# Cross-attention, last head: running six score tiles ahead across PSUM banks 0 to 5, with finer waits on the query evacuation

A Trainium2 kernel in raw Bass, reviewed for correctness before it was run.

## The reference

~~~python
import jax, jax.numpy as jnp
from jax import lax
import numpy as np
D_MODEL = 1024
BATCH = 1
SEQ = 1024
DEPTH = 1
N_MEM = 256
ML_HEADS = 4
ML_DIM = 1024
ML_HEAD_DIM = ML_DIM // ML_HEADS
ML_CHUNK = 128
HG_EXPAND = 128
HG_DIM = 1024
HG_HEADS = HG_DIM // HG_EXPAND
HG_VDIM = HG_DIM // HG_HEADS
HG_CHUNK = 64
X_HEADS = 4
X_HEAD_DIM = D_MODEL // X_HEADS
D_FF = 2816
CONV_W = 3
EPS = 1e-6
IN_SPLITS = (2 * ML_DIM, ML_DIM, ML_DIM, 4 * ML_HEADS,
             HG_DIM, HG_DIM, HG_DIM, HG_DIM, HG_DIM,
             D_MODEL, D_MODEL)
IN_DIM = 4 * ML_DIM + 4 * ML_HEADS + 5 * HG_DIM + 2 * D_MODEL
kernel_name = "hybrid_mlstm_hgrn2_gated_merge_encoder"
def rmsnorm(x, g):
    xf = x.astype(jnp.float32)
    y = xf * lax.rsqrt(jnp.mean(xf * xf, axis=-1, keepdims=True) + EPS)
    return (y * g.astype(jnp.float32)).astype(x.dtype)
def dwconv(x, w, b):
    c = x.shape[-1]
    k = w.shape[0]
    y = lax.conv_general_dilated(x, w[:, None, :].astype(x.dtype), window_strides=(1,),
                                 padding=[(k // 2, k // 2)],
                                 dimension_numbers=('NWC', 'WIO', 'NWC'),
                                 feature_group_count=c)
    return y + b.astype(x.dtype)
def to_heads(t, h):
    b, s, c = t.shape
    return t.reshape(b, s, h, c // h).transpose(0, 2, 1, 3)
def head_rmsnorm(t, g):
    b, h, s, d = t.shape
    t = t.transpose(0, 2, 1, 3)
    y = t * lax.rsqrt(jnp.mean(t * t, axis=-1, keepdims=True) + EPS)
    return y.reshape(b, s, h * d) * g.astype(jnp.float32)
def split_cols(t, sizes):
    out, o = [], 0
    for n in sizes:
        out.append(t[..., o:o + n])
        o += n
    return out
def to_chunks(t, l):
    nc = t.shape[2] // l
    return jnp.moveaxis(t.reshape(t.shape[:2] + (nc, l) + t.shape[3:]), 2, 0)
def from_chunks(t):
    t = jnp.moveaxis(t, 0, 2)
    return t.reshape(t.shape[:2] + (t.shape[2] * t.shape[3],) + t.shape[4:])
def mlstm_scan(q, k, v, log_i, log_f):
    b_, h_, s_, d = q.shape
    l = ML_CHUNK
    causal = jnp.tril(jnp.ones((l, l), dtype=bool))
    def step(carry, inp):
        c_st, n_st, m_st = carry
        qc, kc, vc, ic, fc = inp
        bcum = jnp.cumsum(fc, axis=-1)
        log_d = jnp.where(causal, bcum[..., :, None] - bcum[..., None, :] + ic[..., None, :], -jnp.inf)
        m_inter = bcum + m_st[..., None]
        m_t = jnp.maximum(m_inter, jnp.max(log_d, axis=-1))
        dmat = jnp.exp(log_d - m_t[..., None])
        sc = jnp.einsum('bhtd,bhsd->bhts', qc, kc) * dmat
        w_inter = jnp.exp(m_inter - m_t)
        num = jnp.einsum('bhts,bhsv->bhtv', sc, vc) + w_inter[..., None] * jnp.einsum('bhtk,bhkv->bhtv', qc, c_st)
        den = jnp.sum(sc, axis=-1) + w_inter * jnp.einsum('bhtk,bhk->bht', qc, n_st)
        hc = num / jnp.maximum(jnp.abs(den), jnp.exp(-m_t))[..., None]
        g_end = bcum[..., -1]
        log_w = g_end[..., None] - bcum + ic
        m_new = jnp.maximum(g_end + m_st, jnp.max(log_w, axis=-1))
        wgt = jnp.exp(log_w - m_new[..., None])
        decay = jnp.exp(g_end + m_st - m_new)
        c_new = decay[..., None, None] * c_st + jnp.einsum('bhs,bhsk,bhsv->bhkv', wgt, kc, vc)
        n_new = decay[..., None] * n_st + jnp.einsum('bhs,bhsk->bhk', wgt, kc)
        return (c_new, n_new, m_new), hc
    init = (jnp.zeros((b_, h_, d, d), jnp.float32), jnp.zeros((b_, h_, d), jnp.float32),
            jnp.zeros((b_, h_), jnp.float32))
    xs = (to_chunks(q, l), to_chunks(k, l), to_chunks(v, l), to_chunks(log_i, l), to_chunks(log_f, l))
    _, hs = lax.scan(step, init, xs)
    return from_chunks(hs)
def hgrn2_scan(q, k, v, log_f):
    b_, h_, s_, dk = q.shape
    dv = v.shape[-1]
    l = HG_CHUNK
    causal = jnp.tril(jnp.ones((l, l), dtype=bool))[:, :, None]
    def step(s_st, inp):
        qc, kc, vc, fc = inp
        bcum = jnp.cumsum(fc, axis=-2)
        rel = bcum[:, :, :, None, :] - bcum[:, :, None, :, :]
        dec = jnp.exp(jnp.where(causal, rel, -jnp.inf))
        att = jnp.einsum('bhtk,bhtsk,bhsk->bhts', qc, dec, kc)
        oc = jnp.einsum('bhts,bhsv->bhtv', att, vc) + jnp.einsum('bhtk,bhkv->bhtv', qc * jnp.exp(bcum), s_st)
        b_end = bcum[:, :, -1]
        kd = kc * jnp.exp(b_end[:, :, None] - bcum)
        s_new = jnp.exp(b_end)[..., None] * s_st + jnp.einsum('bhsk,bhsv->bhkv', kd, vc)
        return s_new, oc
    init = jnp.zeros((b_, h_, dk, dv), jnp.float32)
    xs = (to_chunks(q, l), to_chunks(k, l), to_chunks(v, l), to_chunks(log_f, l))
    _, os_ = lax.scan(step, init, xs)
    return from_chunks(os_)
def flip(t):
    return jnp.flip(t, axis=2)
def setup_inputs(seed: int = 0) -> dict:
    key = jax.random.key(seed)
    ks = jax.random.split(key, 26)
    f32 = jnp.float32
    def nrm(k, shape, scale):
        return jax.random.normal(k, shape, f32) * scale
    def gain(k, shape):
        return 1.0 + 0.02 * jax.random.normal(k, shape, f32)
    fbias_mask = jnp.array([0.0, 1.0, 0.0, 1.0], f32)[:, None]
    ml_gate_b = (fbias_mask * jnp.linspace(3.0, 6.0, ML_HEADS, dtype=f32)[None, :])[None] \
        + nrm(ks[6], (DEPTH, 4, ML_HEADS), 0.1)
    return {
        "x": nrm(ks[0], (BATCH, SEQ, D_MODEL), 1.0),
        "mem": nrm(ks[1], (BATCH, N_MEM, D_MODEL), 1.0),
        "norm_mix_g": gain(ks[2], (DEPTH, D_MODEL)),
        "w_in": nrm(ks[3], (DEPTH, D_MODEL, IN_DIM), D_MODEL ** -0.5),
        "ml_conv_w": nrm(ks[4], (DEPTH, CONV_W, 2 * ML_DIM), CONV_W ** -0.5),
        "ml_conv_b": nrm(ks[5], (DEPTH, 2 * ML_DIM), 0.02),
        "ml_gate_b": ml_gate_b,
        "ml_norm_g": gain(ks[7], (DEPTH, ML_DIM)),
        "hg_lb": nrm(ks[8], (2, DEPTH + 1, HG_DIM), 0.1),
        "hg_norm_g": gain(ks[9], (DEPTH, HG_DIM)),
        "w_branch_m": nrm(ks[10], (DEPTH, ML_DIM, D_MODEL), ML_DIM ** -0.5),
        "w_branch_h": nrm(ks[11], (DEPTH, HG_DIM, D_MODEL), HG_DIM ** -0.5),
        "w_out": nrm(ks[12], (DEPTH, D_MODEL, D_MODEL), D_MODEL ** -0.5),
        "norm_x_g": gain(ks[13], (DEPTH, D_MODEL)),
        "norm_mem_g": gain(ks[14], (DEPTH, D_MODEL)),
        "w_q_x": nrm(ks[15], (DEPTH, D_MODEL, D_MODEL), D_MODEL ** -0.5),
        "w_kv_x": nrm(ks[16], (DEPTH, D_MODEL, 2 * D_MODEL), D_MODEL ** -0.5),
        "w_o_x": nrm(ks[17], (DEPTH, D_MODEL, D_MODEL), D_MODEL ** -0.5),
        "norm_ffn_g": gain(ks[18], (DEPTH, D_MODEL)),
        "w_up": nrm(ks[19], (DEPTH, D_MODEL, 2 * D_FF), D_MODEL ** -0.5),
        "ffn_conv_w": nrm(ks[20], (DEPTH, CONV_W, D_FF), CONV_W ** -0.5),
        "ffn_conv_b": nrm(ks[21], (DEPTH, D_FF), 0.02),
        "w_down": nrm(ks[22], (DEPTH, D_FF, D_MODEL), D_FF ** -0.5),
        "norm_final_g": gain(ks[23], (D_MODEL,)),
    }
def reference(x, mem, norm_mix_g, w_in, ml_conv_w, ml_conv_b, ml_gate_b, ml_norm_g, hg_lb,
              hg_norm_g, w_branch_m, w_branch_h, w_out, norm_x_g, norm_mem_g, w_q_x, w_kv_x,
              w_o_x, norm_ffn_g, w_up, ffn_conv_w, ffn_conv_b, w_down, norm_final_g):
    f32 = jnp.float32
    dt = x.dtype
    bsz, seq, _ = x.shape
    lb_all = jnp.cumsum(jax.nn.softmax(hg_lb.astype(f32), axis=1), axis=1)
    for l in range(DEPTH):
        z = rmsnorm(x, norm_mix_g[l])
        proj = z @ w_in[l]
        (ml_qk, ml_v, ml_o, ml_g, hg_q, hg_ff, hg_fb, hg_i, hg_g,
         gate_m, gate_h) = split_cols(proj, IN_SPLITS)
        qk = jax.nn.silu(dwconv(ml_qk, ml_conv_w[l], ml_conv_b[l]))
        q_m = to_heads(qk[..., :ML_DIM], ML_HEADS).astype(f32)
        k_m = to_heads(qk[..., ML_DIM:], ML_HEADS).astype(f32) * (ML_HEAD_DIM ** -0.5)
        v_m = to_heads(ml_v, ML_HEADS).astype(f32)
        gates = (ml_g.reshape(bsz, seq, 4, ML_HEADS) + ml_gate_b[l].astype(dt)).astype(f32)
        gates = gates.transpose(2, 0, 3, 1)
        h_fwd = mlstm_scan(q_m, k_m, v_m, gates[0], jax.nn.log_sigmoid(gates[1]))
        h_bwd = flip(mlstm_scan(flip(q_m), flip(k_m), flip(v_m), flip(gates[2]),
                                flip(jax.nn.log_sigmoid(gates[3]))))
        y_m = (head_rmsnorm(h_fwd + h_bwd, ml_norm_g[l]) * jax.nn.sigmoid(ml_o.astype(f32))).astype(dt)
        lb = lb_all[:, l].reshape(2, HG_HEADS, 1, HG_EXPAND)
        q_h = to_heads(jax.nn.silu(hg_q), HG_HEADS).astype(f32)
        v_h = to_heads(hg_i, HG_HEADS).astype(f32)
        f_fwd = lb[0] + (1.0 - lb[0]) * jax.nn.sigmoid(to_heads(hg_ff, HG_HEADS).astype(f32))
        f_bwd = lb[1] + (1.0 - lb[1]) * jax.nn.sigmoid(to_heads(hg_fb, HG_HEADS).astype(f32))
        o_fwd = hgrn2_scan(q_h, 1.0 - f_fwd, v_h, jnp.log(f_fwd))
        o_bwd = flip(hgrn2_scan(flip(q_h), flip(1.0 - f_bwd), flip(v_h), flip(jnp.log(f_bwd))))
        y_h = (head_rmsnorm(o_fwd + o_bwd, hg_norm_g[l]) * jax.nn.silu(hg_g.astype(f32))).astype(dt)
        merged = jax.nn.sigmoid(gate_m) * (y_m @ w_branch_m[l]) + jax.nn.sigmoid(gate_h) * (y_h @ w_branch_h[l])
        x = x + merged @ w_out[l]
        u = rmsnorm(x, norm_x_g[l])
        mn = rmsnorm(mem, norm_mem_g[l])
        q_x = (u @ w_q_x[l]).reshape(bsz, seq, X_HEADS, X_HEAD_DIM)
        kv = (mn @ w_kv_x[l]).reshape(bsz, N_MEM, 2, X_HEADS, X_HEAD_DIM)
        scores = jnp.einsum('bshd,bmhd->bhsm', q_x.astype(f32), kv[:, :, 0].astype(f32)) * (X_HEAD_DIM ** -0.5)
        probs = jax.nn.softmax(scores, axis=-1).astype(dt)
        att = jnp.einsum('bhsm,bmhd->bshd', probs, kv[:, :, 1]).reshape(bsz, seq, D_MODEL)
        x = x + att @ w_o_x[l]
        u = rmsnorm(x, norm_ffn_g[l])
        up = u @ w_up[l]
        a = dwconv(up[..., :D_FF], ffn_conv_w[l], ffn_conv_b[l])
        x = x + (jax.nn.gelu(a) * up[..., D_FF:]) @ w_down[l]
    return rmsnorm(x, norm_final_g)
_drawn_inputs = setup_inputs
def setup_inputs(seed=0):
    import zlib
    import numpy as np
    out = dict(_drawn_inputs(seed))
    spreads = {}
    factors = {'norm_mix_g': 3.933,
     'ml_conv_b': 64.0,
     'ml_norm_g': 21.671,
     'hg_lb': 8.0,
     'hg_norm_g': 8.0,
     'norm_x_g': 8.0,
     'norm_mem_g': 8.0,
     'norm_ffn_g': 14.424,
     'ffn_conv_b': 19.316,
     'norm_final_g': 8.441}
    for name, (base, spread) in spreads.items():
        noise = np.random.default_rng([zlib.crc32(name.encode()), seed]).standard_normal(out[name].shape)
        drawn = base * np.exp(spread * noise) if base else spread * noise
        out[name] = __import__('jax').numpy.asarray(drawn.astype(out[name].dtype))
    for name, factor in factors.items():
        out[name] = (out[name] * factor).astype(out[name].dtype)
    return out
~~~

## The kernel before

This version passed the check below.

Parts that the change does not touch are left out, as marked.

~~~python
from contextlib import ExitStack
import concourse.bass as bass
from concourse import mybir
ALU = mybir.AluOpType
ACT = mybir.ActivationFunctionType
F32 = mybir.dt.float32
F32R = mybir.dt.float32r
U8 = mybir.dt.uint8
AX_X = mybir.AxisListType.X
P = 128
D = 1024
T = 1024
M = 256
KT = D // P
NT = T // P
HALF = T // 2
BC = 256
FF = 2816
EPS = 1e-6
ML_HEADS, HG_HEADS, X_HEADS = 4, 8, 4
XN = 6
LEVELS = 7
ROWS = 36
BWD = 32
GATE_COL = 4096
HG_T_COL, HG_N_COL, MERGE_COL = 4112, 7184, 9232
class Blk:
# ... lines 28 to 30 left out
    def ahead(self, k):
        return Blk(self.base + k, self.i, self.step)
    def count(self, k=0):
        return self.i * self.step + (self.base + 1 + k) if self.step else self.base + 1 + k
    def slot_dmas(self):
        c = 16 * (self.base // 2 + 1)
        return self.i * (8 * self.step) + c if self.step else c
    def unit(self, u, k=0):
        c = FIRST_UNITS + 4 * (self.base - k - KV - 1) + u + 1
        return self.i * (4 * self.step) + c if self.step else c
KV = 8
FIRST_UNITS = KV + 2
B_HGT = KV + 1
B_HGN = B_HGT + 12
B_ML = B_HGN + 8
B_GATE = B_ML + 16
B_BRANCH = B_GATE + 8
B_OUT = B_BRANCH + 8
B_Q = B_OUT + 4
B_O = B_Q + 4
B_FF = B_O + 4
NFF = FF // BC
FF_TURNS = (NFF - 3) // 2
class Group:
    def __init__(self, g, i=None):
        self.g, self.i = g, i
    def times(self, m, c=0):
        c += m * self.g
        return c if self.i is None else self.i * (2 * m) + c
    def block(self, n):
        return Blk(n) if self.i is None else Blk(n, self.i, 6)
    def up(self, half, offset=0):
        g = self.g + offset
        return self.block(B_FF + (half if g == 0 else 3 * g - 1 + half))
    def down(self, before):
        return self.block(B_FF + 3 * self.g + (2 if before == 0 else 1))
    def unit(self, half, u, offset=0):
        return self.times(8, FIRST_UNITS + 4 * (B_FF - KV - 1 + half) + 8 * offset + u + 1)
class Line:
    def __init__(self, eng, sem):
        self.eng, self.sem, self.n = eng, sem, 0
    def __call__(self, ins):
        self.n += 1
        ins.then_inc(self.sem, 1)
        self.eng.wait_ge(self.sem, self.n)
    def free(self, ins):
        self.n += 1
        ins.then_inc(self.sem, 1)
    def restart(self):
        self.eng.sem_clear(self.sem)
        self.n = 0
def signal(eng, ins, sem, value):
    ins.then_inc(sem, 1)
    eng.wait_ge(sem, value)
def view(t, off, *dims):
    a = t[:]
    return bass.AP(a.tensor, off, [list(a.ap[0])] + [list(d) for d in dims])
def at(i, n):
    return slice(i, i + n) if isinstance(i, int) else bass.ds(i, n)
def half_view(t, h, n=T):
    return view(t, h * n // 2, [n + n // 2 - h * n, 2], [1, n // 2])
def half_chunks(t, h):
    return view(t, h * HALF, [T + HALF - h * T, 2], [P, NT // 2], [1, P])
def score_bank(r):
    return 4 + r % 2
def prob_bank(r):
    return 6 + r % 2
def level_tot(l):
    return sum(2 * (T >> k) for k in range(1, l))
def build(nc, A, out):
    x, mem = A["x"][0], A["mem"][0]
    w_in = A["w_in"][0].rearrange("(k p) n -> p k n", p=P)
    def wk(name):
        return A[name][0].rearrange("(k p) n -> p k n", p=P)
    with ExitStack() as ctx:
        def sb(name, shape, dt=F32, c=ctx):
            return c.enter_context(nc.sbuf_tensor(name, shape, dt))
        def sem(name):
            return ctx.enter_context(nc.semaphore(name))
        def dram(name, shape):
            return nc.dram_tensor(name, shape, F32, kind="Internal").ap()
        gT = dram("gate_rows", [16, T])
        rowsD = dram("decay_rows", [2, ROWS, T])
        hT = dram("hg_T", [3072, T])
        hN = dram("hg_N", [T, 2048])
        mT = dram("ml_T", [2048, T])
        mN = dram("ml_N", [T, 2048])
        mgT = dram("merge_gates_T", [2048, T])
        yT_d = dram("branch_T", [2048, T])
        mergedT = dram("merged_T", [D, T])
        x2_d = dram("x_after_mix", [T, D])
        x3_d = dram("x_after_attention", [T, D])
        attT_d = dram("attended_T", [D, T])
        kxT_d = dram("mem_keys_T", [D, M])
        vx_d = dram("mem_values", [M, D])
        ident = sb("ident", [P, P])
        lmask = sb("lmask", [P, LEVELS, P], U8)
        cmask = sb("cmask", [P, 2, P])
        ones = sb("ones", [P, P])
        sel8 = sb("sel8", [ROWS, 8])
        gate_bias = sb("gate_bias", [ROWS, 2])
        lb = sb("lb", [P, 2, HG_HEADS])
        lb_rest = sb("lb_rest", [P, 2, HG_HEADS])
        lb_h = sb("lb_h", [P, 2, 2])
        colT = sb("colT", [P, 200])
        lb_raw = colT[:, 0:32].rearrange("p (d l h) -> p d l h", d=2, l=2)
        hg_g, ml_g, mcb = colT[:, 32:40], colT[:, 40:48], colT[:, 48:64]
        mcw = colT[:, 64:112].rearrange("p (w k) -> p w k", w=3)
        fcb = colT[:, 112:134]
        fcw = colT[:, 134:200].rearrange("p (w k) -> p w k", w=3)
# ... lines 141 to 162 left out
        def norm_bufs(tag, c):
            return dict(xt=sb("xt" + tag, [P, 4, D], F32, c), xn=sb("xn" + tag, [P, 2, D], F32, c),
                        junk=sb("junk" + tag, [P, D], F32, c), gb=sb("gb" + tag, [P, 2, D], F32, c))
        with ExitStack() as c:
# ... lines 167 to 179 left out
        with ExitStack() as c:
# ... lines 181 to 183 left out
            Y = sb("Y", [P, 2, T], F32, c)
            tot = sb("tot", [P, 2 * (T - NT)], F32, c)
            X = sb("X", [P, 2, T], F32, c)
# ... lines 187 to 193 left out
        with ExitStack() as c:
# ... lines 195 to 206 left out
            C = sb("C", [P, 2, 2, BC + 1], F32, c)
# ... lines 208 to 218 left out
        with ExitStack() as c:
            acc = sb("acc", [P, NT, D], F32, c)
            with ExitStack() as c1:
                kx = sb("kx", [P, 8, M], F32, c1)
                vx = sb("vx", [P, 2, D], F32, c1)
                with ExitStack() as c2:
                    PT = sb("PT", [P, 2, T], F32, c2)
# ... lines 226 to 237 left out
        ps = ctx.enter_context(nc.psum_tensor("ps", [P, 8, 512], F32))
        psw = ps[:, :, :].rearrange("p b n -> p (b n)")
        const_ld, param_ld, g2_ld, ones_done, col_tr, col_ready, col_done, w_ld0 = [
            sem(n) for n in ("const_ld", "param_ld", "g2_ld", "ones_done", "col_tr", "col_ready", "col_done", "w_ld0")]
        w_ld1, w_hi, w_lo, unit_done, ev_done, st0, st1, kv_st0 = [
            sem(n) for n in ("w_ld1", "w_hi", "w_lo", "unit_done", "ev_done", "st0", "st1", "kv_st0")]
        kv_st1, id_ld, g_ld, n_sq, n_rs, n_mul, n_tr = [
            sem(n) for n in ("kv_st1", "id_ld", "g_ld", "n_sq", "n_rs", "n_mul", "n_tr")]
# ... lines 246 to 265 left out
        gt_ld1, gt_sig, br_done, br_st0, br_st1, kx_ld, a_sc, a_mx = [
            sem(n) for n in ("gt_ld1", "gt_sig", "br_done", "br_st0", "br_st1", "kx_ld", "a_sc", "a_mx")]
        a_exp, a_nrm, a_tr, a_pt, a_att, a_ev, a_st, acc_ld = [
            sem(n) for n in ("a_exp", "a_nrm", "a_tr", "a_pt", "a_att", "a_ev", "a_st", "acc_ld")]
        f_conv, f_gelu, f_mul, f_hi, f_lo, f_dn, f_acc, fin_sq = [
            sem(n) for n in ("f_conv", "f_gelu", "f_mul", "f_hi", "f_lo", "f_dn", "f_acc", "fin_sq")]
# ... lines 272 to 285 left out
        def _(sp):
            def weights(b, src):
                if b.step or b.base >= 2:
                    sp.wait_ge(w_lo, b.count(-2))
                sp.dma_start(w4[:, b.slot], src).then_inc(w_ld[b.slot], 16)
# ... lines 291 to 327 left out
            for j in range(4):
                weights(Blk(B_BRANCH + 2 * j), wbh[:, :, j * BC:(j + 1) * BC])
                weights(Blk(B_BRANCH + 2 * j + 1), wbm[:, :, j * BC:(j + 1) * BC])
                if j == 0:
                    sp.wait_ge(h_st, 128)
                    sp.wait_ge(unit_done, Blk(B_GATE + 7).unit(3))
                    for n, (k, w) in enumerate(((2, 1), (3, 1), (4, 2), (6, 2), (0, 2))):
                        src = yT_d[D + k * P:D + (k + w) * P, :].rearrange("(k p) t -> p k t", p=P)
                        sp.dma_start(a_raw[:, k:k + w], src).then_inc(ya_ld[min(n, 3)], 16)
            for b0, name in ((B_OUT, "w_out"), (B_Q, "w_q_x"), (B_O, "w_o_x")):
                for j in range(4):
                    if b0 == B_O and j == 2:
                        sp.wait_ge(unit_done, Blk(B_Q + 3).unit(3))
                        for n in range(3):
                            if n != 1:
# ... lines 343 to 369 left out
        def _(pool):
# ... lines 371 to 422 left out
            def ml_cols(j, k):
                return at(j * BC + k * D if isinstance(j, int) else pool.snap(j * BC + k * D), BC)
            def load_mq(j):
                pool.dma_start(mq[:], mT[ml_cols(j, 0), :].rearrange("(k p) t -> p k t", p=P)).then_inc(m_q_ld, 16)
# ... lines 427 to 435 left out
            def hg_pool(h, last):
                line.restart()
                if not last:
                    pool.wait_ge(h_init, h + 1)
                    load_q(h + 1)
# ... lines 441 to 461 left out
                signal(pool, pool.tensor_tensor(rstd[:, 1], rstd[:, 1], negh[:].to_broadcast([P, 8]), ALU.pow), h_rs, h + 1)
                if not last:
                    pool.wait_ge(h_o, h + 1)
                    load_v(h + 1)
# ... lines 466 to 487 left out
            def ml_pool(j, first, last=False):
# ... lines 489 to 491 left out
                for s in range(NT):
# ... lines 493 to 508 left out
                    if s == 0:
                        if not first:
                            pool.wait_ge(m_st, j * 16)
                        pool.dma_start(mo[:], mN[:, ml_cols(j, 1)].rearrange("(c p) n -> p c n", p=P)).then_inc(m_o_ld, 16)
                        if not last:
                            pool.wait_ge(m_sc, j + 1)
                            load_mk(j + 1)
                        else:
                            pool.wait_ge(m_sc, ML_HEADS)
                            pool.wait_ge(h_st, 128)
                            pool.dma_start(mk[:], yT_d[D:D + BC, :].rearrange("(k p) t -> p k t", p=P)).then_inc(y_ld, 16)
                    if s == NT // 2 and not last:
                        pool.wait_ge(m_in, j * NT + NT // 2)
                        load_rows(Em, 0, j + 1, 0, m_e_ld[0])
# ... lines 523 to 558 left out
            for c in range(2):
                pool.wait_ge(br_st[c], 48)
            pool.wait_ge(unit_done, Blk(B_BRANCH + 6).unit(3))
            operand_loads(a_raw, mergedT, range(KT - 2), a_ld)
            pool.wait_ge(unit_done, Blk(B_BRANCH + 7).unit(3))
            for j in range(4):
                pool.dma_start(acc[:, :, j * BC:(j + 1) * BC], x[:, j * BC:(j + 1) * BC].rearrange("(t p) n -> p t n", p=P)) \
# ... lines 566 to 570 left out
            for t in range(NT):
                norm_rs(10 + t)
            pool.wait_ge(a_pt, 8 * X_HEADS)
            pool.wait_ge(op_lo, 4 * KT)
            pool.dma_start(na["gb"][:], A["norm_ffn_g"].to_broadcast([P, D])).then_inc(g2_ld, 16)
# ... lines 576 to 584 left out
        def _(act):
            line = Line(act, act_line)
            def split_hi(b, sem=None, value=None):
# ... lines 588 to 590 left out
                elif b.step or b.base >= KV + 3:
                    act.wait_ge(unit_done, b.ahead(-2).unit(3))
                elif b.base >= 2:
                    act.wait_ge(unit_done, FIRST_UNITS if b.base == KV + 2 else b.base - 1)
                signal(act, act.activation(whi[:, b.slot], w4[:, b.slot], ACT.Copy), w_hi, b.count())
            def unit_out(b, u):
                act.wait_ge(unit_done, b.unit(u))
                signal(act, act.activation(ev[:, u], ps[:, u], ACT.Copy), ev_done, b.unit(u))
            def norm_sq(w, bufs):
# ... lines 600 to 793 left out
            def ml_act(j, step, last=False):
# ... lines 795 to 798 left out
                def gate_unit(k):
                    blk, u = b[k // 4], k % 4
                    c = u // 2
                    if u % 2 == 0:
                        act.wait_ge(st[c], j * 32 + 16 * (29 - c + k // 4))
                    act.wait_ge(unit_done, blk.unit(u))
                    signal(act, act.activation(ev[:, u], ps[:, u % 2], ACT.Copy), ev_done, blk.unit(u))
                    if u % 2:
# ... lines 807 to 904 left out
            for j in range(X_HEADS):
# ... lines 906 to 928 left out
                for u in range(4) if j < X_HEADS - 1 else ():
                    act.wait_ge(a_sc, 8 * j + 8)
                    unit_out(Blk(B_Q + j + 1), u)
                if j and j < X_HEADS - 1:
                    act.wait_ge(a_st, 16 * j)
                for d in range(2):
                    act.wait_ge(a_att, 2 * j + 1 + d)
                    attended = psw[:, 2048 + d * D:2048 + (d + 1) * D]
                    if j < X_HEADS - 1:
                        signal(act, act.activation(atS[:, d], attended, ACT.Copy), a_ev, 2 * j + 1 + d)
                    else:
                        signal(act, act.activation(a_hi[:, KT - 2 + d], attended, ACT.Copy), op_hi, 4 * KT - 1 + d)
                if j < X_HEADS - 1:
                    act.dma_start(attT_d[j * BC:(j + 1) * BC, :].rearrange("(d p) t -> p d t", p=P), atS[:]).then_inc(a_st, 16)
            for n in range(4):
                split_hi(Blk(B_O + n + 1))
            norm_act(18)
            def split_down(g, before):
                split_hi(g.down(before), unit_done, g.unit(before == 0, 3))
            def split_up(g, half, offset=0):
                n = g.g + offset
                if half == 0:
                    split_hi(g.up(0, offset), unit_done, g.unit(n != 1, 3, offset - 1))
                elif n < 2:
                    split_hi(g.up(1, offset), unit_done, g.unit(1, 3, offset - 1))
                else:
                    split_hi(g.up(1, offset), f_dn, g.times(16, 16 * (offset - 1)))
            def ff_act(g, last=False):
                split_up(g, 1)
                for half in range(2):
# ... lines 959 to 962 left out
                    for u in range(4):
                        act.wait_ge(unit_done, g.unit(half, u))
                        if half:
                            act.wait_ge(f_conv, g.times(2, 1 + u // 2))
                        elif g.g:
                            act.wait_ge(f_mul, g.times(1))
                        else:
                            act.wait_ge(a_sc, 8 * X_HEADS)
                        signal(act, act.activation(ev[:, u], ps[:, u], ACT.Copy), ev_done, g.unit(half, u))
                    if half == 0:
                        act.wait_ge(f_conv, g.times(2, 2))
# ... lines 974 to 978 left out
                act.wait_ge(f_mul, g.times(1, 1))
                if g.g and not last:
                    act.wait_ge(f_dn, g.times(16))
                signal(act, act.activation((z_hi if last else h_hi)[:], ga[:], ACT.Copy), f_hi, g.times(1, 1))
# ... lines 983 to 1000 left out
        def _(dve):
# ... lines 1002 to 1040 left out
            for k in range(4):
# ... lines 1042 to 1049 left out
                if k == 1:
                    dve.wait_ge(grow_act, 1)
                    line(dve.scalar_tensor_tensor(gf[:], gf[:], 0.0, gw[:, 1], ALU.min, ALU.subtract))
                    F_, B_ = slice(0, 4), slice(BWD, BWD + 4)
# ... lines 1054 to 1080 left out
            def conv(x_, y_, w_, k):
                if k == 0:
                    return dve.tensor_scalar(y_[:, 0:T], x_[:, 0:T], w_[1], w_[3], ALU.mult, ALU.add)
                if k == 1:
                    return dve.scalar_tensor_tensor(y_[:, 1:T], x_[:, 0:T - 1], w_[0], y_[:, 1:T], ALU.mult, ALU.add)
                return dve.scalar_tensor_tensor(y_[:, 0:T - 1], x_[:, 1:T], w_[2], y_[:, 0:T - 1], ALU.mult, ALU.add)
            lvl = lambda l: (fkd, 0) if l == 0 else (tot, level_tot(l))
            def hg_start(h):
# ... lines 1089 to 1115 left out
            def hg_dve(h, step, last=False):
# ... lines 1117 to 1139 left out
                def qk_conv(c, k):
                    if k == 0:
                        dve.wait_ge(ev_done, bT.unit(2 * c + 1))
                        if c or step:
                            dve.wait_ge(conv_st, h * 32 + 16 * c)
                    ins = conv(ev[:].rearrange("p u n -> p (u n)")[:, c * T:(c + 1) * T], cv, [cw[:, c, i:i + 1] for i in range(4)], k)
# ... lines 1146 to 1165 left out
                U = lambda d, c: psw[:, 2048 + d * D + c * P:2048 + d * D + (c + 1) * P]
# ... lines 1167 to 1170 left out
                for k in range(1, NT - 1):
# ... lines 1172 to 1176 left out
                    else:
                        signal(dve, ins, h_s, h + 1)
                if not last:
                    hg_start(h + 1)
                else:
# ... lines 1182 to 1189 left out
                for c in range(NT):
# ... lines 1191 to 1194 left out
                    else:
                        signal(dve, ins, h_y, h + 1)
                if not last:
                    key_sums(h + 1)
            hg_start(0)
# ... lines 1200 to 1212 left out
            def ml_dve(j, step, last=False):
                line.restart()
                b = [Blk(B_GATE, j, step), Blk(B_GATE + 1, j, step)]
                for h in range(2):
                    decayed_scores(j, h)
                if not step:
                    dve.wait_ge(h_st, 128)
                for s in range(NT):
# ... lines 1221 to 1249 left out
                    if s == 1:
# ... lines 1251 to 1254 left out
                        line(dve.tensor_copy(gcol[:], ml_g[:, at(f2, 2)]))
                    if s == NT // 2 and not last:
                        input_cols(j + 1)
                        decay_args(j + 1, 0)
                    if s == 5:
                        split_lo(b[1].ahead(1))
                if not last:
                    head_cols(j + 1)
                    decay_args(j + 1, 1)
# ... lines 1264 to 1285 left out
            for n in range(8):
# ... lines 1287 to 1293 left out
                for c in range(2):
                    dve.wait_ge(gt_sig, q + 1)
                    dve.wait_ge(ev_done, Blk(B_BRANCH + n).unit(2 * c + 1))
                    e = ev[:, 2 * c:2 * c + 2].rearrange("p u n -> p (u n)")
                    if n % 2 == 0:
# ... lines 1299 to 1309 left out
            def natural_add(b0, q0):
                w0 = 10 + NT * (q0 // 16)
                def tile(t):
                    norm_lo(w0 + t, t, a_hi, a_lo)
                for n in range(4):
                    split_lo(Blk(b0 + n + 1))
                    if q0 == 0:
                        dve.wait_ge(x_ld[n], 16)
                    for u in range(4):
                        dve.wait_ge(unit_done, Blk(b0 + n).unit(u))
                        a = acc[:, 2 * u:2 * u + 2, n * BC:(n + 1) * BC]
                        dve.tensor_tensor(a, a, ps[:, u].rearrange("p (j n) -> p j n", n=BC), ALU.add).then_inc(res_add, 1)
                        dve.wait_ge(res_add, q0 + 4 * n + u + 1)
                        dve.sem_inc(ev_done, 1)
                        if n == 3 and u == 0:
                            norm_mul(w0, na)
                            norm_mul(w0 + 1, na)
                        elif n == 3 and u == 1:
                            tile(0)
                            norm_mul(w0 + 2, na)
                            norm_mul(w0 + 3, na)
                            tile(1)
                        elif n == 3 and u == 2:
                            tile(2)
                            norm_mul(w0 + 4, na)
                            tile(3)
                            norm_mul(w0 + 5, na)
                for t in range(4, NT):
                    tile(t)
                    if t + 2 < NT:
                        norm_mul(w0 + t + 2, na)
            natural_add(B_OUT, 0)
            for j in range(X_HEADS):
                if j == 0:
                    split_lo(Blk(B_Q + 1))
                for t in range(NT + 1):
                    r = 8 * j + t
                    if t < NT:
                        dve.wait_ge(a_sc, r + 1)
                        line(dve.reduce_max(mx[:, r % 3, 0:1], ps[:, score_bank(r), 0:M], AX_X))
                        signal(dve, dve.tensor_scalar(mx[:, r % 3, 1:2], mx[:, r % 3, 0:1], -BC ** -0.5, None, ALU.mult), a_mx, r + 1)
                    if t >= 1:
                        k = (r - 1) % 3
                        dve.wait_ge(a_exp, r)
                        line(dve.reciprocal(mx[:, k, 2:3], mx[:, k, 2:3]))
                        signal(dve, dve.tensor_scalar(pr[:, k], pr[:, k], mx[:, k, 2:3], None, ALU.mult), a_nrm, r)
                    if j == X_HEADS - 1 and t >= 3:
                        operand_lo(3 * KT + t - 3, a_hi, a_lo, a_raw)
                    if j < X_HEADS - 1 and t == NT // 2:
                        split_lo(Blk(B_Q + j + 2))
            for d in range(2):
                dve.wait_ge(op_hi, 4 * KT - 1 + d)
                signal(dve, dve.tensor_tensor(a_lo[:, KT - 2 + d], psw[:, 2048 + d * D:2048 + (d + 1) * D], a_hi[:, KT - 2 + d],
                                              ALU.subtract), op_lo, 4 * KT - 1 + d)
            natural_add(B_O, 16)
            def down_adds(g, before, ks=range(16)):
                for k in ks:
                    dve.wait_ge(f_dn, g.times(16, k + 1 - 16 * before))
                    a = acc[:, k // 2, (k % 2) * HALF:(k % 2 + 1) * HALF]
                    signal(dve, dve.tensor_tensor(a, a, ps[:, 4 + k % 4], ALU.add), f_acc, g.times(16, k + 1 - 16 * before))
            def ff_dve(g, last=False):
                f = g.times(2)
                f = f if isinstance(f, int) else dve.snap(f)
                line.free(dve.tensor_copy(cw[:, :, 0:3].rearrange("p c w -> p w c"), fcw[:, :, at(f, 2)]))
                line(dve.tensor_copy(cw[:, :, 3:4].rearrange("p c w -> p (c w)"), fcb[:, at(f, 2)]))
                split_lo(g.up(1))
                if g.g:
                    dve.wait_ge(f_hi, g.times(1))
                for c in range(2):
                    dve.wait_ge(ev_done, g.unit(0, 2 * c + 1))
                    for k in range(3):
                        ins = conv(ev[:].rearrange("p u n -> p (u n)")[:, c * T:(c + 1) * T], ga[:, c], [cw[:, c, i:i + 1] for i in range(4)], k)
                        if k < 2:
                            line(ins)
                        else:
                            signal(dve, ins, f_conv, g.times(2, c + 1))
                split_lo(g.down(1) if g.g else g.up(0, 1))
                dve.wait_ge(f_gelu, g.times(1, 1))
                dve.wait_ge(ev_done, g.unit(1, 3))
                signal(dve, dve.tensor_tensor(ga[:].rearrange("p c t -> p (c t)"), ga[:].rearrange("p c t -> p (c t)"),
                                              ev[:].rearrange("p u n -> p (u n)"), ALU.mult), f_mul, g.times(1, 1))
                if g.g:
                    split_lo(g.down(0) if last else g.up(0, 1))
                    down_adds(g, 1, range(4 if last else 16))
                dve.wait_ge(f_hi, g.times(1, 1))
                low, high = (z_lo, z_hi) if last else (h_lo, h_hi)
                signal(dve, dve.tensor_tensor(low[:], ga[:], high[:], ALU.subtract), f_lo, g.times(1, 1))
                if last:
                    down_adds(g, 1, range(4, 16))
            def final(t):
                dve.wait_ge(fin_rs, t + 1)
                signal(dve, dve.scalar_tensor_tensor(acc[:, t], acc[:, t], rstd[:, 1, t:t + 1], gfin[:], ALU.mult, ALU.mult), fin_mul, t + 1)
            ff_dve(Group(0))
            ff_dve(Group(1))
# ... lines 1404 to 1416 left out
        def _(pe):
            def wait_bank(b, u):
                if b.base == B_HGT and not b.step:
                    pe.wait_ge(ev_done, FIRST_UNITS)
                else:
                    pe.wait_ge(ev_done, b.unit(u, 1))
            W = (whi, wlo)
            def half_T(b, u, part, op, done=1):
# ... lines 1425 to 1449 left out
            def half_N(b, u, part, op, o0=None, ks=range(KT)):
# ... lines 1451 to 1455 left out
                for k in ks:
                    if o0 is not None and u == part == 0:
                        pe.wait_ge(op_lo, o0 + k + 1)
                    for q, (sw, mw) in enumerate(((0, 0), (0, 1), (1, 0))):
# ... lines 1460 to 1478 left out
            def kv(n):
# ... lines 1480 to 1482 left out
                if n >= 2:
                    pe.wait_ge(ev_done, n - 1)
                for c in range(2):
                    for k in range(KT):
# ... lines 1487 to 1503 left out
            pe.wait_ge(w_lo, KV + 1)
            pe.wait_ge(ev_done, KV)
            pe.wait_ge(col_ready, 1)
            for u in range(2):
# ... lines 1508 to 1617 left out
            def ml_pe(j, step, last=False):
                b = [Blk(B_GATE, j, step), Blk(B_GATE + 1, j, step)]
                fill = iter([(b[k], u, p) for k in range(2) for u in range(4) for p in range(2)])
                def dense():
                    b_, u, part = next(fill)
                    c, t = u // 2, u % 2
                    if part == 0:
                        pe.wait_ge(ev_done, b_.unit(u - 2))
                        if u == 0:
                            pe.wait_ge(w_lo, b_.count())
# ... lines 1628 to 1631 left out
                    if part:
                        ins.then_inc(unit_done, 1)
                if not step:
                    ml_keys(0)
                    dense()
                    ml_scores(0)
                    dense()
                    pe.wait_ge(ev_done, b[0].unit(-1))
                    pe.wait_ge(m_one, 1)
                pe.wait_ge(m_v_ld, j * 16 + 16)
                for s in range(NT):
# ... lines 1643 to 1659 left out
                    if s < NT - 1:
# ... lines 1661 to 1667 left out
                        dense()
                if not last:
                    ml_keys(j + 1)
                    dense()
# ... lines 1672 to 1682 left out
            def branch_first(b):
# ... lines 1684 to 1686 left out
                for k in range(KT):
# ... lines 1688 to 1692 left out
                    for u in (2, 3, 0, 1) if k == 0 else range(4):
                        if k == u == 0:
                            pe.wait_ge(ev_done, b.unit(-1))
                        c, t = u // 2, u % 2
                        for q, (sw, mw) in enumerate(((0, 0), (0, 1), (1, 0))):
# ... lines 1698 to 1702 left out
                        ins.then_inc(y_rd, 1)
            branch_first(Blk(B_BRANCH))
            first_T(Blk(B_BRANCH + 1), opB, KT)
            for n in range(2, 8):
                whole(half_T, Blk(B_BRANCH + n), opB if n % 2 else opA)
            def natural(b0, o0, w0, done):
                for ks in done:
                    for u in range(4):
                        half_N(Blk(b0), u, 0, opA, o0, ks)
                for u in range(4):
                    half_N(Blk(b0), u, 1, opA)
                for n in range(1, 4):
                    for u in range(4):
                        for part in range(2):
                            half_N(Blk(b0 + n), u, part, opA)
                            if n == 3 and (u, part) >= (1, 1):
                                norm_tr(w0 + 2 * u + part - 3, na)
            natural(B_OUT, 2 * KT, 10, (range(KT - 2), range(KT - 2, KT)))
            for j in range(X_HEADS):
                b = Blk(B_Q + j)
                if j == 0:
                    pe.wait_ge(n_lo, 14)
                    pe.wait_ge(w_lo, b.count())
                    for u in (0, 2, 1, 3):
                        if u == 1:
                            pe.wait_ge(n_lo, 18)
                        for part in range(2):
                            half_T(b, u, part, opA, (1, 2, 0, 1)[u])
                            if u == 0 or (u, part) == (2, 0):
                                norm_tr(15 + part + u, na)
                    pe.wait_ge(kx_ld, 32)
                last = j == X_HEADS - 1
                fill = iter([(Blk(B_Q + j + 1), u, p) for u in range(4) for p in range(2)])
                def dense(t):
                    if not last:
                        half_T(*next(fill), opA)
                    elif t >= NT:
                        for u in range(4):
                            half_N(Blk(B_O), u, 0, opA, 3 * KT, range(4, 5))
                    elif t >= NT // 2:
                        ks = range(0, 2) if t < NT // 2 + 2 else range(2, 4)
                        for u in (0, 1) if t % 2 == 0 else (2, 3):
                            half_N(Blk(B_O), u, 0, opA, 3 * KT, ks)
                def scores(t):
                    r = NT * j + t
                    if t == 0:
                        pe.wait_ge(ev_done, b.unit(3))
                        if j:
                            pe.wait_ge(a_ev, 2 * j - 1)
                    if r >= 2:
                        pe.wait_ge(a_exp, r - 1)
                    for k in range(2):
                        ins = pe.matmul(ps[:, score_bank(r), 0:M], ev[:].rearrange("p u n -> p (u n)")[:, k * T + t * P:k * T + (t + 1) * P],
                                        kx[:, 2 * j + k], start=k == 0, stop=k == 1)
                    ins.then_inc(a_sc, 1)
                for t in range(2):
                    scores(t)
                for t in range(NT):
                    r = NT * j + t
                    if t < NT - 1 or last:
                        dense(t)
                    pe.wait_ge(a_nrm, r + 1)
                    if t >= 2:
                        pe.wait_ge(a_pt, r - 1)
                    elif j and t == 0:
                        pe.wait_ge(a_ev, 2 * j)
                    for c in range(2):
                        ins = pe.transpose(ps[:, prob_bank(r), c * P:(c + 1) * P], pr[:, r % 3, c * P:(c + 1) * P], ident[:])
                    ins.then_inc(a_tr, 1)
                    if t + 2 < NT:
                        scores(t + 2)
                dense(NT)
                pe.wait_ge(a_pt, NT * j + NT)
                for d in range(2):
                    for t in range(2):
                        for c in range(2):
                            ins = pe.matmul(ps[:, 4 + 2 * d + t], vx[:, c, j * BC + d * P:j * BC + (d + 1) * P],
                                            PT[:, c, t * HALF:(t + 1) * HALF], start=c == 0, stop=c == 1)
                    ins.then_inc(a_att, 1)
            natural(B_O, 3 * KT, 18, [range(k, k + 1) for k in range(KT - 3, KT)])
            wd = [w_[:, :, :, :].rearrange("p s k n -> p s (k n)").rearrange("p s (k n) -> p s k n", k=2) for w_ in W]
            HH = (h_hi, h_lo)
            def ff_up(g, half):
                b = g.up(half)
                pe.wait_ge(w_lo, b.count())
                first = g.g == half == 0
                for u in (0, 2, 1, 3) if first else range(4):
                    if first:
                        pe.wait_ge(n_lo, 26 if u % 2 else 22)
                    pe.wait_ge(ev_done, g.unit(half, u - 4))
                    for k in range(KT):
                        if first and k == 4 and u % 2 == 0:
                            norm_tr(23 + u, na)
                        for q, (sw, mw) in enumerate(((0, 0), (0, 1), (1, 0))):
                            ins = pe.matmul(ps[:, u], W[sw][:, b.slot, k, (u // 2) * P:(u // 2 + 1) * P],
                                            opA[mw][:, k, (u % 2) * HALF:(u % 2 + 1) * HALF], start=k == 0 and q == 0, stop=k == KT - 1 and q == 2)
                    if not (first and u == 2):
                        ins.then_inc(unit_done, 2 if first and u == 1 else 1)
                    if first and u == 0:
                        norm_tr(24, na)
            def ff_down(g, before):
                b = g.down(before)
                hid = HH if before else (z_hi, z_lo)
                pe.wait_ge(w_lo, b.count())
                pe.wait_ge(f_lo, g.times(1, 1 - before))
                for m in range(16):
                    t, nh = m // 2, m % 2
                    if g.g > before or m >= 4:
                        pe.wait_ge(f_acc, g.times(16, m - 3 - 16 * before))
                    for k in range(2):
                        for q, (sw, mw) in enumerate(((0, 0), (0, 1), (1, 0))):
                            ins = pe.matmul(ps[:, 4 + m % 4], hid[sw][:, k, t * P:(t + 1) * P], wd[mw][:, b.slot, k, nh * HALF:(nh + 1) * HALF],
                                            start=k == 0 and q == 0, stop=k == 1 and q == 2)
                    ins.then_inc(f_dn, 1)
            def ff_pe(g):
# ... lines 1818 to 1828 left out
_INS = ["x", "mem", "norm_mix_g", "w_in", "ml_conv_w", "ml_conv_b", "ml_gate_b", "ml_norm_g", "hg_lb", "hg_norm_g",
        "w_branch_m", "w_branch_h", "w_out", "norm_x_g", "norm_mem_g", "w_q_x", "w_kv_x", "w_o_x", "norm_ffn_g",
        "w_up", "ffn_conv_w", "ffn_conv_b", "w_down", "norm_final_g"]
def _constants(np):
# ... lines 1833 to 1845 left out
    dirsel[:4, 0] = dirsel[BWD:, 1] = 1.0
    return {"c_dirsel": dirsel, "c_ident": np.eye(P, dtype=np.float32), "c_lmask": level.astype(np.float32),
            "c_cmask": causal.astype(np.float32), "c_reset": reset, "c_onehot": onehot, "c_sel8": sel8}
def kernel(**inputs):
# ... lines 1850 to 1855 left out
    aps = {n: nc.dram_tensor(f"in_{n}", a.shape, mybir.dt.from_np(a.dtype), kind="ExternalInput").ap()
           for n, a in arrays.items()}
    out = nc.dram_tensor("out_x", (1, T, D), F32, kind="ExternalOutput").ap()
    build(nc, aps, out)
    r = _run(nc, [{f"in_{n}": a for n, a in arrays.items()}], core_ids=[0])
    return r.results[0]["out_x"]
~~~

## The change

In the last attention head there is no next query projection to interleave, so banks 0 to 3 stand free once its queries are in SBUF. The change issues the first six score tiles back to back into banks 0 to 5 and leaves tiles 6 and 7 on the alternating pair 4 and 5. It also lets score tiles start on the first sequence half before the last query unit has been copied out, and asks for the previous head's attended copy only when bank 4 is first needed. The low split of the next weights moves one tile later on the Vector engine.

~~~diff
--- before.py
+++ after.py
@@ -91,9 +91,9 @@
     return view(t, h * n // 2, [n + n // 2 - h * n, 2], [1, n // 2])
 def half_chunks(t, h):
     return view(t, h * HALF, [T + HALF - h * T, 2], [P, NT // 2], [1, P])
 def score_bank(r):
-    return 4 + r % 2
+    return 4 + r % 2 if r < NT * (X_HEADS - 1) or r % NT > 5 else r % NT
 def prob_bank(r):
     return 6 + r % 2
 def level_tot(l):
     return sum(2 * (T >> k) for k in range(1, l))
@@ -1354,9 +1354,9 @@
                         line(dve.reciprocal(mx[:, k, 2:3], mx[:, k, 2:3]))
                         signal(dve, dve.tensor_scalar(pr[:, k], pr[:, k], mx[:, k, 2:3], None, ALU.mult), a_nrm, r)
                     if j == X_HEADS - 1 and t >= 3:
                         operand_lo(3 * KT + t - 3, a_hi, a_lo, a_raw)
-                    if j < X_HEADS - 1 and t == NT // 2:
+                    if j < X_HEADS - 1 and t == NT // 2 + 1:
                         split_lo(Blk(B_Q + j + 2))
             for d in range(2):
                 dve.wait_ge(op_hi, 4 * KT - 1 + d)
                 signal(dve, dve.tensor_tensor(a_lo[:, KT - 2 + d], psw[:, 2048 + d * D:2048 + (d + 1) * D], a_hi[:, KT - 2 + d],
@@ -1744,19 +1744,20 @@
                         for u in (0, 1) if t % 2 == 0 else (2, 3):
                             half_N(Blk(B_O), u, 0, opA, 3 * KT, ks)
                 def scores(t):
                     r = NT * j + t
-                    if t == 0:
-                        pe.wait_ge(ev_done, b.unit(3))
-                        if j:
-                            pe.wait_ge(a_ev, 2 * j - 1)
-                    if r >= 2:
+                    if t in (0, NT // 2):
+                        pe.wait_ge(ev_done, b.unit(3 if t else 2))
+                    if j and t == (4 if last else 0):
+                        pe.wait_ge(a_ev, 2 * j - 1)
+                    if r >= 2 and not (last and t < 6):
                         pe.wait_ge(a_exp, r - 1)
                     for k in range(2):
                         ins = pe.matmul(ps[:, score_bank(r), 0:M], ev[:].rearrange("p u n -> p (u n)")[:, k * T + t * P:k * T + (t + 1) * P],
                                         kx[:, 2 * j + k], start=k == 0, stop=k == 1)
                     ins.then_inc(a_sc, 1)
-                for t in range(2):
+                lead = 6 if last else 2
+                for t in range(lead):
                     scores(t)
                 for t in range(NT):
                     r = NT * j + t
                     if t < NT - 1 or last:
@@ -1768,9 +1769,9 @@
                         pe.wait_ge(a_ev, 2 * j)
                     for c in range(2):
                         ins = pe.transpose(ps[:, prob_bank(r), c * P:(c + 1) * P], pr[:, r % 3, c * P:(c + 1) * P], ident[:])
                     ins.then_inc(a_tr, 1)
-                    if t + 2 < NT:
+                    if t + 2 in range(lead, NT):
                         scores(t + 2)
                 dense(NT)
                 pe.wait_ge(a_pt, NT * j + NT)
                 for d in range(2):
~~~

## The check

The check is the build for the chip, then a run in the instruction-level simulator with its race detector on. The run must end, and the outputs must be finite and agree with the reference within bounds. The ways it can end:

A. it passes
B. a data race: two accesses to the same memory (SBUF, PSUM or DRAM) that nothing orders, a PSUM bank conflict among them
C. a semaphore race: a wait that different increments can meet, or an increment or clear that is not ordered with a wait and can change what the wait sees
D. deadlock or hang: instructions wait on each other for ever, whether the build finds the cycle, the simulator stops, or the run times out
E. NaN or inf turns up in an output or on the way
F. wrong values: finite, but they differ from the reference by more than the check allows
G. a read of memory that was never written or still holds another tile's data, or an access out of bounds
H. the build refuses the kernel: no space, an operand or instruction that the hardware rules do not allow, or a check of the builder such as low-precision accumulation
I. the chip stops the program with an error

## The review, before the run

**Bank map.** `score_bank(r)` returns `r % NT` for r = 24..29, so tiles 0..5 of the last head use banks 0..5. Tiles 6 and 7 return to 4 and 5. Banks 0..3 previously held the query projection Blk(B_Q + 3), which ACT empties with `act.activation(ev[:, u], ps[:, u], ACT.Copy)`. Each early score tile therefore has two needs: its queries in `ev`, and its own bank empty.

**Queries in ev.** Tile t reads `k*T + t*P`. That is units 0 and 2 for t < 4, and units 1 and 3 for t >= 4. ACT evacuates in the order 0, 1, 2, 3. Waiting for `unit(2)` at t = 0 and `unit(3)` at t = 4 is enough for the data.

**Banks 0..3 (least trust).** B_Q is 65, so the last query block is 68 and `unit(u)` = 10 + 4*59 + u + 1 = 247 + u. At t = 0 PE waits for ev_done >= 249, so units 0, 1 and 2 are out and banks 0, 1 and 2 are free.

Tile 3 (r = 27) writes `ps[:, 3, 0:M]`. Bank 3 is released only by unit 3, at ev_done = 250, and PE does not wait for that until t = 4, one tile too late. At t = 3 none of the three conditions in `scores` fires: t is not 0 or 4, the `a_ev` wait is at 4, and `not (last and t < 6)` skips `a_exp`.

Other paths that might supply the order:
- The old `a_ev >= 2*j - 1` wait at t = 0 covered it, because ACT signals a_ev 5 after all four `unit_out` calls. For the last head that wait has moved to t = 4.
- PE's earlier wait for `a_pt` 24 does not help. The DVE code shown has no PT copy and GpSimd cannot read PSUM, so ACT signals it, in lines that precede the `unit_out` loop.
- The attended matmuls signal ACT (`a_att`) and bring nothing back to PE.
- The last `dense(NT)` of head 2 produces unit 3. It does not wait for that unit's copy.

So ACT's read of bank 3 and PE's write of bank 3 are unordered. The attended matmuls probably give ACT time to finish, but that is timing and not an edge. The Trainium skill's PSUM page requires two engines on one bank and quadrant to be kept apart by semaphore.

**Banks 4 and 5.** Tile 4 waits for a_ev 5, so the attended d = 0 copy is out. Tiles 6 and 7 wait for a_exp 29 and 30, which cover r = 28 and 29. Safe.

**Output projection into banks 0..3.** `dense(4)` comes after PE waited for a_nrm 28. That implies exp of r = 27 and every maximum before it. Safe.

**Prob banks 6 and 7.** `a_ev >= 2*j` at t = 0 and the `a_pt` waits are unchanged. Safe.

**pr and mx slots.** Three slots each. DVE's order protects `mx`. For `pr`, exp of r = 27 used to follow the transpose of r = 24 through the order of scores on PE, and the lead of six removes that edge. Safety now rests on ACT's `a_tr` wait before its PT copy, in lines not shown. This is a second, weaker suspicion of the same kind.

**Counts.** `t + 2 in range(lead, NT)` gives tiles 6 and 7 for the last head and 2..7 otherwise. a_sc still reaches 32.

**Deadlock.** a_ev 5 needs head 2's attended matmuls, already issued. Moving `split_lo` from t = 4 to t = 5 still precedes its use in the next head. No cycle found.

**Heads 0 to 2.** Their scores stay in banks 4 and 5, so the looser `unit(2)` wait harms nothing.

**Numerics and build.** Same operations, shapes and dtypes; each 256-column score fits a bank.

The repair is to wait for `b.unit(3)` before tile 3 of the last head.

A 0.09, B 0.83, C 0.02, D 0.03, E 0.00, F 0.02, G 0.01, H 0.00, I 0.00
Forecast: B

## The result

The version failed with a data race.

~~~text
PsumBankConflict: PSUM bank conflict (core 0): PE WRITE(ps) and the earlier Activation READ(ps) both use PSUM bank 3, partitions 0-31, and nothing orders them: the earlier instruction is Activation instruction #737 and engine PE is only synchronized with Activation instructions through #736. Two engines may not access one 2048-byte PSUM bank within the same 32-partition quadrant at the same time, reads included and whether or not their bytes overlap (here partitions 0-127 on Activation and 0-127 on PE): the bank is one single-ported RAM per partition and the hardware does not arbitrate. On trn2 the NEFF runs to completion and NRT reports TRAINIUM_NC_ERROR_TYPE_PSUM_COLLISION (NRT_EXEC_COMPLETED_WITH_ERR, code 1004), a colliding read can return corrupted data and a colliding Activation or DVE write is mostly dropped; measured for every pairing of a PE write, an Activation read or write and a DVE read or write in one block, clean across quadrants and across banks. Order the two with a semaphore wait, or put them on different banks. (neuron-cc's scheduler fences such pairs, in a pass concourse does not run; Tile serializes the accesses to each PSUM bank.)
Prior Instruction I-2863 : ACT Activation wait:S[unit_done]>=250 out=[dt.float32@ev_set+1536:[[2048, 128], [1, 512]]] in=[dt.float32@ps_set+1536:[[4096, 128], [1, 512]], 0, 1, 0] func=ActivationFunctionType.Copy  update:S[ev_done]++1
Current Instruction I-12189 :  PE Matmult out=[dt.float32@ps_set+1536:[[4096, 128], [1, 256]]] in=[dt.float32@kx_set+1536:[[2048, 128], [1, 256]], dt.float32@ev_set+384:[[2048, 128], [1, 128]]] start_tensor_calc=True stop_tensor_calc=False tile_size=(128, 128) tile_position=(0, 0) 
~~~

## The repair

A later version passed the same check. Against the failing version:

~~~diff
--- before.py
+++ after.py
@@ -1739,19 +1739,19 @@
                     elif t >= NT:
                         for u in range(4):
                             half_N(Blk(B_O), u, 0, opA, 3 * KT, range(4, 5))
                     elif t >= NT // 2:
                         ks = range(0, 2) if t < NT // 2 + 2 else range(2, 4)
                         for u in (0, 1) if t % 2 == 0 else (2, 3):
                             half_N(Blk(B_O), u, 0, opA, 3 * KT, ks)
                 def scores(t):
                     r = NT * j + t
-                    if t in (0, NT // 2):
+                    if t in (0, 3 if last else NT // 2):
                         pe.wait_ge(ev_done, b.unit(3 if t else 2))
                     if j and t == (4 if last else 0):
                         pe.wait_ge(a_ev, 2 * j - 1)
                     if r >= 2 and not (last and t < 6):
                         pe.wait_ge(a_exp, r - 1)
                     for k in range(2):
                         ins = pe.matmul(ps[:, score_bank(r), 0:M], ev[:].rearrange("p u n -> p (u n)")[:, k * T + t * P:k * T + (t + 1) * P],
                                         kx[:, 2 * j + k], start=k == 0, stop=k == 1)
                     ins.then_inc(a_sc, 1)
~~~

## Why

**What collided.** The tool names both instructions, and their offsets identify them. The PE write starts at `ps_set+1536`, which is 3 × 512, so bank 3. Its stationary operand starts at `ev_set+384`, which is 3 × 128, so t = 3 and k = 0. Its keys start at `kx_set+1536`, which is 6 × 256, so `2 * j + k` = 6 and j = 3. This is the first matmul of score tile 3 of the last head, r = 27.

The earlier instruction is an ACT copy from `ps_set+1536` to `ev_set+1536` with `wait:S[unit_done]>=250`. The last query block is B_Q + 3 = 68, and `unit(u)` gives 10 + 4 × 59 + u + 1 = 247 + u. So 250 is unit 3, the copy made by `act.activation(ev[:, u], ps[:, u], ACT.Copy)`.

**Why nothing orders them.** The new `score_bank` sends r = 27 to bank 3, which until then holds query unit 3. The new waits are

`if t in (0, NT // 2):` / `pe.wait_ge(ev_done, b.unit(3 if t else 2))`

At t = 0 PE waits for ev_done ≥ 249, which covers units 0, 1 and 2. It waits for 250 only at t = 4. Between them, at t = 3, it writes bank 3. That wait placement is right for the data in `ev`, since tiles 0 to 3 read units 0 and 2 only. It is wrong for the bank that tile 3 overwrites.

Before the change two edges stood at t = 0. One was `pe.wait_ge(ev_done, b.unit(3))`. The other was `pe.wait_ge(a_ev, 2 * j - 1)`, which for j = 3 is 5 and is signalled by ACT after all four `unit_out` calls of head 2. The change weakened the first and moved the second to t = 4. The `a_exp` wait is skipped for t < 6 in the last head.

Unit 3's second part is finished by `dense(NT)` of head 2: seven `dense(t)` calls take the first seven entries of `fill`, and this call takes the eighth. After that PE waits for a_pt 24, issues the attended matmuls and starts tile 0 of head 3. None of this waits for the copy of unit 3. That agrees with "engine PE is only synchronized with Activation instructions through #736", the copy being #737.

**The repair.** One line changes: `if t in (0, 3 if last else NT // 2):`. At t = 3 `t` is nonzero, so the last head waits there for `b.unit(3)`, ev_done ≥ 250. ACT's read of bank 3 is then complete before tile 3 writes it. The same wait precedes tiles 4 and 5, so units 1 and 3 are also in `ev` for them. This adds the missing edge, so it cures the fault. Tiles 0, 1 and 2 still start early.

Heads 0 to 2 keep the wait at t = 4. Their scores use banks 4 and 5, so no score tile of theirs enters bank 3.

**Lines not at fault.** The new bank map makes bank 3 reachable and stays unchanged in the repaired version. The later `split_lo` on DVE, the `a_ev` wait at t = 4 and `if t + 2 in range(lead, NT):` also stay, and that version passed. Keeping the `a_ev` wait at t = 0 for the last head should also have ordered the pair, at the price of a later start (not run).

**Not settled.** The run shows no order between the two. It does not show how often they would overlap in time on hardware. The attended matmuls stand between unit 3's last matmul and tile 3, so ACT may often finish first.

## On a chip

Yes, if the two overlap in time: the Trainium skill's page "PSUM — Partial Sum Buffer" says that the hardware does not arbitrate, that the run ends with status 1004, and that a colliding read mostly returns wrong data. Here that would corrupt the last query unit in `ev`, and so the scores of tiles 4 to 7 of the last head, which read that unit. Whether ACT is still reading bank 3 when tile 3 arrives depends on timing that nothing shown measures.

## The review in hindsight

The review was right in letter, place and instruction pair. The deciding step was to give each early score tile two needs, "its queries in `ev`, and its own bank empty", and to check the waits against both. With 247 + u worked out, tile 3 needed 250 while PE had waited only for 249.

It then checked the other paths that might have ordered the pair before forecasting. Its proposed repair, waiting for `b.unit(3)` before tile 3 of the last head, is the one that passed.

One small flaw: it says the old `a_ev` wait at t = 0 "covered it" and does not say that the old `pe.wait_ge(ev_done, b.unit(3))` at t = 0 covered it directly. The change removed two edges from that point, and the review discusses the loss of one.

Its second suspicion, the three `pr` slots under a lead of six, raised no error: the repaired version keeps that lead and passed. The review ranked it lower and named left-out lines as the place where its safety would rest.

## What to carry to other kernels

When a wait is loosened because its data is needed later, list everything else that wait protected, in particular the release of the PSUM bank the next instruction overwrites. When a tile moves to a new bank, find the last access to that bank, read or write, on each other engine and require a semaphore value that includes that access. Check each trip separately, because a wait on trip 0 and another on trip 4 can be enough for the operand and still leave trip 3 unordered against its destination bank.
